# A change to a kernel

A Trainium2 kernel in Tile. Each change is traced through the code before it is run; then its result is given, and at the end why.

## The inputs

From the reference program:

~~~python
D_MODEL = 1024
BATCH = 1
SEQ = 1024
DEPTH = 1
MIX_WIDTH = D_MODEL
HEAD_DIM = 64
A_WIDTH = MIX_WIDTH // 2
B_WIDTH = MIX_WIDTH - A_WIDTH
A_GROUPS = A_WIDTH // HEAD_DIM
A_GROUP_DIM = A_WIDTH // A_GROUPS
B_HEADS = B_WIDTH // HEAD_DIM
CHUNK = 128
Q_BLOCK = 128
D_FF = ((8 * D_MODEL // 3 + 255) // 256) * 256
COL_A_U = 0
COL_A_V = COL_A_U + A_WIDTH
COL_B_Q = COL_A_V + A_WIDTH
COL_B_K = COL_B_Q + B_WIDTH
COL_B_V = COL_B_K + B_WIDTH
COL_B_F = COL_B_V + B_WIDTH
IN_COLS = COL_B_F + B_HEADS
RMS_EPS = 1e-6
LN_EPS = 1e-5
kernel_name = "hymba_gmlp_fox_hybrid_block"
_first_inputs = setup_inputs
_narrow_inputs = setup_inputs
~~~

The reference program's inputs, by name, type and shape:

~~~text
x: float32 [1, 1024, 1024]
pre_mix_gain: float32 [1, 1024]
w_in: float32 [1, 1024, 2568]
ln_v_gain: float32 [1, 512]
ln_v_bias: float32 [1, 512]
w_spatial: float32 [1, 8, 128, 128]
b_spatial: float32 [1, 8, 128]
b_forget: float32 [1, 8]
out_norm_a_gain: float32 [1, 512]
out_norm_b_gain: float32 [1, 512]
w_out: float32 [1, 1024, 1024]
post_mix_gain: float32 [1, 1024]
pre_ffn_gain: float32 [1, 1024]
w_ffn_in: float32 [1, 1024, 5632]
w_ffn_out: float32 [1, 2816, 1024]
post_ffn_gain: float32 [1, 1024]
~~~

## The kernel

This version passes the check below. Parts that the changes do not touch are left out, as marked.

~~~python
from contextlib import ExitStack
import concourse.bass as bass
import concourse.tile as tile
from concourse import mybir
from concourse._compat import with_exitstack
F32 = mybir.dt.float32
F32R = mybir.dt.float32r
AF = mybir.ActivationFunctionType
ALU = mybir.AluOpType
PSUM = bass.MemoryType.PSUM
P = 128
S = 1024
D = 1024
NT = S // P
KT = D // P
AW = 512
NH = 8
HD = 64
NPAIR = NH // 2
NG = 8
DFF = 2816
NF = DFF // P
RMS_EPS = 1e-6
LN_EPS = 1e-5
BIG = 3.0e38
CHUNKS = [1] + [2] * 9 + [3]
# ... lines 27 to 32 stand in the diff
    x = io["x"]
    def pool(name, side=None, space=None):
        kw = dict(name=name, bufs=1, reuse_waits="tile")
        if side is not None:
            kw["side"] = side
        if space is not None:
            kw["space"] = space
        return tc.tile_pool(**kw)
# ... lines 41 to 48 stand in the diff
        uid[0] += 1
        return const.tile([P, n], F32, tag=f"{tag}{n}", name=f"{tag}{n}_{uid[0]}", bufs=16 if n == 1 else 6)
    def stage(name):
        return const.tile([P, 1040], F32, tag="stage", name=name, bufs=3)
# ... lines 53 to 62 stand in the diff
        r = small()
        nc.gpsimd.tensor_tensor(out=r, in0=m, in1=mhalf, op=ALU.pow)
        return r
    def split(src, hi, lo, lo_eng=None):
        nc.scalar.copy(out=hi, in_=src)
        (lo_eng or nc.vector).tensor_tensor(out=lo, in0=src, in1=hi.bitcast(F32), op=ALU.subtract)
    def mm3(o, ah, al, bh, bl, first, last):
# ... lines 70 to 77 stand in the diff
            v = tp.rearrange("p (k t) -> p k t", t=P)
            split(v, hi[:, 4 * b:4 * b + 4, :], lo[:, 4 * b:4 * b + 4, :])
    def tok(t):
        return slice((t % 4) * P, (t % 4) * P + P)
    vs_cm = pool("vsp", side="right")
    vsp = vs_cm.__enter__()
    vs = [vsp.tile([P, NH, 2 * HD], F32R, tag=f"vs{t}", name=f"vs{t}") for t in range(NT)]
    ntp_cm = pool("ntp", side="right")
    ntp = ntp_cm.__enter__()
    nth = [ntp.tile([P, KT, 512], F32R, tag=f"nth{i}", name=f"nth{i}") for i in range(2)]
    ntl = [ntp.tile([P, KT, 512], F32R, tag=f"ntl{i}", name=f"ntl{i}") for i in range(2)]
    fp_cm = pool("fp", side="right")
    fp = fp_cm.__enter__()
    wp_cm = pool("wp")
    wp = wp_cm.__enter__()
    ap_cm = pool("apath")
    ap = ap_cm.__enter__()
    mixd = ap.tile([P, NT, AW], F32, tag="mixd", name="mixd")
    gv = ap.tile([P, AW], F32, tag="gv", name="gv")
    bv = ap.tile([P, AW], F32, tag="bv", name="bv")
    ga = ap.tile([P, AW], F32, tag="ga", name="ga")
# ... lines 99 to 101 left out
    xp_cm = pool("xp")
    xp = xp_cm.__enter__()
    def load_pair(src, width, name, k2, fine=False):
        raw = stage(f"raw_{name}_{k2}")[:, :2 * width].rearrange("p (a w) -> p a w", a=2)
        rows = src[k2 * 2 * P:(k2 + 1) * 2 * P, :].rearrange("(a p) w -> p a w", p=P)
        wh = wp.tile([P, 2, 520], F32R, tag="wch", name=f"wh_{name}_{k2}", bufs=WB)
        wl = wp.tile([P, 2, 520], F32R, tag="wcl", name=f"wl_{name}_{k2}", bufs=WB)
        if fine:
            for a in range(2):
                nc.sync.dma_start(out=raw[:, a, :], in_=rows[:, a, :])
                split(raw[:, a, :], wh[:, a, :width], wl[:, a, :width], nc.gpsimd if a else nc.vector)
        else:
            nc.sync.dma_start(out=raw, in_=rows)
            split(raw, wh[:, :, :width], wl[:, :, :width], nc.gpsimd if k2 % 2 else nc.vector)
        return [(wh[:, a, :], wl[:, a, :]) for a in range(2)]
# ... lines 117 to 159 stand in the diff
        if t + 2 < NT:
            xts[t + 2] = norm_load(t + 2)
        if t + 1 < NT:
# ... lines 163 to 172 stand in the diff
                nc.vector.tensor_tensor(out=fz[:, :, t], in0=o[:, 256:264], in1=bfb, op=ALU.add)
    xp_cm.__exit__(None, None, None)
    up_cm = pool("up")
    up = up_cm.__enter__()
    def ft(name):
        return fp.tile([P, NH * NT], F32, tag=name, name=name)
    z = fz.rearrange("p h t -> p (h t)")
    az, e, u1, d1, lf = ft("az"), ft("e"), ft("u1"), ft("d1"), ft("lf")
    ct = fp.tile([P, P], F32, tag="ct", name="ct")
    car = fp.tile([P, NH, NT], F32, tag="car", name="car")
    crow = fp.tile([P, P], F32, tag="crow", name="crow")
    def log_f():
        nc.vector.scalar_tensor_tensor(out=az, in0=z, scalar=-1.0, in1=z, op0=ALU.mult, op1=ALU.max)
        nc.scalar.activation(e, az, AF.Exp, scale=-1.0)
        nc.vector.tensor_scalar(out=u1, in0=e, scalar1=1.0, scalar2=None, op0=ALU.add)
        nc.scalar.activation(lf, u1, AF.Ln)
        nc.vector.tensor_scalar(out=d1, in0=u1, scalar1=-1.0, scalar2=None, op0=ALU.add)
        nc.vector.tensor_tensor(out=d1, in0=e, in1=d1, op=ALU.subtract)
        nc.vector.reciprocal(out=u1, in_=u1)
        nc.vector.tensor_tensor(out=d1, in0=d1, in1=u1, op=ALU.mult)
# ... lines 193 to 210 left out
    wv = load_chunk(io["w_av"], AW, "av")
    for dst, src in ((gv, "ln_v_gain"), (bv, "ln_v_bias"), (ga, "out_norm_a_gain")):
        nc.sync.dma_start(out=dst, in_=io[src].partition_broadcast(P))
    nc.sync.dma_start(out=bs, in_=io["b_spatial_t"])
    wsr = stage("wsr")[:, :NG * P].rearrange("p (g s) -> p g s", s=P)
    nc.sync.dma_start(out=wsr, in_=io["w_spatial_t"])
    nc.gpsimd.affine_select(out=wsr, in_=wsr, pattern=[[0, NG], [1, P]], base=0, channel_multiplier=-1,
                            compare_op=ALU.is_ge, fill=0.0)
    split(wsr, wsh, wsl, nc.gpsimd)
    log_f()
    vp = {}
    def gate_mix(j):
        vh, vl = vp[j]
        for b in range(4):
            o = bank("S", f"sg_{j}_{b}").rearrange("p (g c d) -> p g c d", c=4, d=HD)
            for g in range(2):
                gg = 2 * b + g
                cs = slice(gg * HD, (gg + 1) * HD)
                mm3(o[:, g], wsh[:, gg, :], wsl[:, gg, :], vh[:, :, cs], vl[:, :, cs], True, True)
            for g in range(2):
                gg = 2 * b + g
# ... lines 232 to 242 stand in the diff
        v = up.tile([P, AW], F32, tag="v", name=f"v_{t}", bufs=3)
        nc.scalar.activation(v, o, AF.Gelu)
        st = small(6, "bn")
        nc.vector.bn_stats(out=st, in_=v)
        mv = small(2, "mv")
        nc.vector.bn_aggr(out=mv, in_=st)
        r = rstd(mv[:, 1:2], 1.0, LN_EPS)
        nc.vector.scalar_tensor_tensor(out=v, in0=v, scalar=mv[:, 0:1], in1=gv, op0=ALU.subtract, op1=ALU.mult)
        nc.vector.scalar_tensor_tensor(out=v, in0=v, scalar=r, in1=bv, op0=ALU.mult, op1=ALU.add)
        if t % 4 == 0:
            vp[t // 4] = [up.tile([P, 4, AW], F32R, tag=f"v{s}", name=f"v{s}_{t}", bufs=1) for s in "hl"]
        vh, vl = vp[t // 4]
# ... lines 255 to 263 stand in the diff
        nc.scalar.activation(a, o, AF.Gelu)
        nc.vector.tensor_tensor(out=a, in0=a, in1=mixd[:, t, :], op=ALU.mult)
        ss = small()
        nc.scalar.activation(mixd[:, t, :], a, AF.Square, accum_out=ss)
        r = rstd(ss, AW, RMS_EPS)
        nc.vector.scalar_tensor_tensor(out=a, in0=a, scalar=r, in1=ga, op0=ALU.mult, op1=ALU.mult)
        nc.sync.dma_start(out=an_d[t * P:(t + 1) * P, :], in_=a)
    up_cm.__exit__(None, None, None)
    ap_cm.__exit__(None, None, None)
# ... lines 273 to 295 stand in the diff
            cbs[2 * p + h] = c
    def qk_steps(p):
        for h in range(2):
            qs[2 * p + h] = qk_tile("q", f"q_{p}_{h}", 4)
            k1s[2 * p + h] = qk_tile("k1", f"k1_{p}_{h}", 4)
        k2s[p] = qk_tile("k2", f"k2_{p}", 2)
        lo, hi = slice(0, HD), slice(HD, 2 * HD)
        for which in range(2):
            oo = [bank("mm", f"qk_{p}_{which}_{half}") for half in range(2)]
            for k in range(KT):
                w = qw[p, which, k // 2]
                for half in range(2):
                    mm3(oo[half], w[:, 0, k % 2, :], w[:, 1, k % 2, :], nth[half][:, k, :], ntl[half][:, k, :],
                        k == 0, k == KT - 1)
                    if k == KT - 1:
                        o = oo[half]
                        ts = slice(half * 512, half * 512 + 512)
                        if which == 0:
                            for h in range(2):
                                own, oth = (lo, hi) if h == 0 else (hi, lo)
                                qt = qs[2 * p + h]
                                nc.scalar.activation(qt[own, ts], o[own, :], AF.Copy, scale=-0.125)
                                nc.vector.scalar_tensor_tensor(out=qt[oth, ts], in0=o[own, :], scalar=-0.125,
                                                               in1=qt[own, ts].bitcast(F32), op0=ALU.mult,
                                                               op1=ALU.subtract)
                        else:
                            ka, kb = [k1s[2 * p + h][:, :].bitcast(F32) for h in range(2)]
                            split(o, k1s[2 * p][:, ts], k2s[p][:, ts])
                            nc.sync.dma_start(out=kb[lo, ts], in_=ka[hi, ts])
                            nc.sync.dma_start(out=kb[hi, ts], in_=ka[hi, ts])
                            nc.sync.dma_start(out=ka[hi, ts], in_=ka[lo, ts])
                    yield
            if p + 1 < NPAIR:
                qk_load(p + 1, which)
    class Block:
        def __init__(self, unit, i):
            self.u, self.i = unit, i
            self.n = (i + 1) * P
            self.nm = f"{unit.hh}_{i}"
        def prep(self):
            i, n, hh = self.i, self.n, self.u.hh
            self.sm = sm = at.tile([P, S], F32, tag="sm", name=f"sm_{self.nm}", bufs=SMB)
            nc.gpsimd.tensor_scalar(out=sm[:, :n], in0=cbs[hh][:, :n], scalar1=csq[:, hh * NT + i:hh * NT + i + 1],
                                    scalar2=1.0, op0=ALU.add, op1=ALU.mult)
            nc.gpsimd.affine_select(out=sm[:, i * P:n], in_=sm[:, i * P:n], pattern=[[-1, P]], base=0,
                                    channel_multiplier=1, compare_op=ALU.is_ge, fill=BIG)
        def scores(self):
            n, hh, sm = self.n, self.u.hh, self.sm
# ... lines 344 to 373 stand in the diff
                    pt = u.pt(j0 // 4)
                    jw = min(4, jn - j)
                    split(tp[:, j * P:(j + jw) * P].rearrange("p (j q) -> p j q", q=P), pt[0][:, :jw, qs_],
                          pt[1][:, :jw, qs_])
    class Unit:
        def __init__(self, p, m, h):
            self.p, self.m, self.h = p, m, h
            self.hh = 2 * p + h
            self.nm = f"{self.hh}_{m}"
            self.blocks = [Block(self, 2 * m), Block(self, 2 * m + 1)]
            self.pts = {}
        def pt(self, j4):
            if j4 not in self.pts:
                self.pts[j4] = [at.tile([P, 4, 2 * P], F32R, tag=f"pt{s}", name=f"pt{s}_{self.nm}_{j4}", bufs=PTB)
                                for s in "hl"]
            return self.pts[j4]
        def values(self):
            m, hh = self.m, self.hh
            o = bank("O", f"o_{self.nm}")
            for j in range(2 * m + 2):
                c0 = 0 if j <= 2 * m else P
                pth, ptl = [t[:, j % 4, c0:] for t in self.pt(j // 4)]
                if j == 0:
                    nc.tensor.matmul(o[:, :2 * P], vs[j][:, hh, :], pth, start=True, stop=False)
# ... lines 398 to 420 stand in the diff
                                  .rearrange("(r q) c -> q r c", q=P), in_=bt)
    wo_cm = pool("wo", side="right")
    woh, wol = [], []
    def load_wo(k):
        wo = wo_pool[0]
        raw = stage(f"woraw{k}")[:, :D]
# ... lines 427 to 461 stand in the diff
            order = [(3, 0), (0, 0), (3, 1), (0, 1), (2, 0), (1, 0), (2, 1), (1, 1)]
        else:
            order = [(0, 0), (3, 0), (0, 1), (3, 1), (1, 0), (2, 0), (1, 1), (2, 1)]
        units += [Unit(p, m, h) for m, h in order]
    blocks = [b for u in units for b in u.blocks]
    NB = len(blocks)
# ... lines 468 to 488 stand in the diff
        if n + 3 < NB:
            if (n + 3) % PB == 0 and n + 3 > 0:
                cb_load((n + 3) // PB)
# ... lines 492 to 545 stand in the diff
    n2p = n2_cm.__enter__()
    n2h = [n2p.tile([P, KT, 512], F32R, tag=f"n2h{i}", name=f"n2h{i}") for i in range(2)]
    n2l = [n2p.tile([P, KT, 512], F32R, tag=f"n2l{i}", name=f"n2l{i}") for i in range(2)]
    gu_cm = pool("gua")
    gu_pools = [gu_cm.__enter__()]
    mx_cm = pool("mix")
    mx = mx_cm.__enter__()
    gb = mx.tile([P, AW], F32, tag="gb", name="gb")
    junk = mx.tile([P, AW], F32, tag="junk", name="junk")
    gpm = mx.tile([P, D], F32, tag="gpm", name="gpm")
    gpf = mx.tile([P, D], F32, tag="gpf", name="gpf")
    nc.sync.dma_start(out=gpm, in_=io["post_mix_gain"].partition_broadcast(P))
    def vs_tile(slot, name):
# ... lines 559 to 585 stand in the diff
                                           op0=ALU.mult, op1=ALU.mult)
        nc.vector.tensor_tensor(out=xt, in0=xt, in1=tmp, op=ALU.add)
        nc.sync.dma_start(out=h_d[t * P:(t + 1) * P, :], in_=xt)
        s2 = small()
        nc.scalar.activation(tmp, xt, AF.Square, accum_out=s2)
        r = rstd(s2, D, RMS_EPS)
        nc.vector.scalar_tensor_tensor(out=tmp, in0=xt, scalar=r, in1=gpf, op0=ALU.mult, op1=ALU.mult)
        normed[t] = tmp
    def norm2_tr(t):
        transposed(lambda k: normed[t][:, k * P:(k + 1) * P], n2h[t // 4][:, :, tok(t)], n2l[t // 4][:, :, tok(t)],
                   f"n2{t}")
    gw = {}
    def gu_load(f):
        for which in range(2):
            raw = stage(f"graw_{f}_{which}")[:, :D].rearrange("p (k c) -> p k c", c=P)
            nc.sync.dma_start(out=raw, in_=io["w_gu"][which * NF + f])
            pl = gu_pools[f % 2]
            wh = pl.tile([P, KT, P], F32R, tag="gh", name=f"gh_{f}_{which}", bufs=2)
            wl = pl.tile([P, KT, P], F32R, tag="gl", name=f"gl_{f}_{which}", bufs=2)
            split(raw, wh, wl)
            gw[f, which] = (wh, wl)
    x_load(0)
    merge_start(2)
    nc.sync.dma_start(out=gb, in_=io["out_norm_b_gain"].partition_broadcast(P))
    nc.sync.dma_start(out=gpf, in_=io["pre_ffn_gain"].partition_broadcast(P))
    x_load(1)
# ... lines 612 to 625 stand in the diff
            norm2_tr(t - 1)
        if t == 4:
            gu_load(0)
    mx_cm.__exit__(None, None, None)
    wo_cm.__exit__(None, None, None)
    vs_cm.__exit__(None, None, None)
    ff_cm = pool("ffn")
# ... lines 633 to 638 stand in the diff
        for f in range(sum(CHUNKS[:c]), sum(CHUNKS[:c + 1])):
            if f > 0:
                gu_load(f)
            h_ = ff.tile([P, S], F32R, tag="fh", name=f"fh_{f}", bufs=3)
            l_ = ff.tile([P, S], F32R, tag="fl", name=f"fl_{f}", bufs=3)
# ... lines 644 to 651 stand in the diff
                if f == 0 and half == 0:
                    norm2_tr(NT - 1)
                s = ff.tile([P, 512], F32, tag="silu", name=f"silu_{f}_{half}", bufs=2)
                nc.scalar.activation(s, og, AF.Silu)
                fx = ff.tile([P, 512], F32, tag="fx", name=f"fx_{f}_{half}", bufs=2)
                nc.vector.tensor_tensor(out=fx, in0=ou, in1=s, op=ALU.mult)
                hs = slice(half * 512, half * 512 + 512)
                split(fx, h_[:, hs], l_[:, hs], nc.gpsimd)
            raw = stage(f"oraw_{f}")[:, :D]
            nc.sync.dma_start(out=raw, in_=io["w_ffn_out"][f * P:(f + 1) * P, :])
            wh = ff.tile([P, D], F32R, tag="oh", name=f"oh_{f}", bufs=3)
            wl = ff.tile([P, D], F32R, tag="ol", name=f"ol_{f}", bufs=3)
            split(raw, wh, wl)
            vh_.append(wh)
            vl_.append(wl)
        if c == 0:
            acc = [ff.tile([P, D], F32, tag=f"acc{t}", name=f"acc{t}") for t in range(NT)]
            gpo = ff.tile([P, D], F32, tag="gpo", name="gpo")
            nc.sync.dma_start(out=gpo, in_=io["post_ffn_gain"].partition_broadcast(P))
        for t in range(NT):
            ts = slice(t * P, (t + 1) * P)
            if c == NCH - 1:
# ... lines 674 to 680 stand in the diff
                for j in range(CHUNKS[c]):
                    mm3(o, fh[j][:, ts], fl[j][:, ts], vh_[j][:, cs], vl_[j][:, cs], j == 0, j == CHUNKS[c] - 1)
                if c == 0:
                    nc.scalar.copy(out=acc[t][:, cs], in_=o)
                else:
# ... lines 686 to 705 stand in the diff
def kernel(**inputs):
    import numpy as np
    import concourse.bacc as bacc
    from concourse.bass_utils import run_bass_kernel_spmd
    a = {k: np.asarray(v) for k, v in inputs.items()}
    w_in = a["w_in"][0]
    w_gu = a["w_ffn_in"][0]
    def tiles(w, n):
        return w.reshape(KT, P, n, P).transpose(2, 1, 0, 3)
    arrays = {
        "x": a["x"][0],
        "w_au": w_in[:, 0:512],
        "w_av": w_in[:, 512:1024],
        "w_qk": tiles(w_in[:, 1024:2048], 8),
        "w_bvf": w_in[:, 2048:2568],
        "w_spatial_t": a["w_spatial"][0].transpose(2, 0, 1),
        "b_spatial_t": a["b_spatial"][0].T,
        "w_out": a["w_out"][0],
        "w_gu": tiles(w_gu, 2 * NF),
# ... lines 725 to 731 left out
    io = {k[3:]: nc.dram_tensor(k, v.shape, mybir.dt.from_np(v.dtype), kind="ExternalInput").ap()
# ... lines 733 to 738 left out
~~~

## The check

Each version is built for the chip and then run in the instruction-level simulator with its race detector on. The run must end, and the outputs must be finite and agree with the reference within bounds. A version can fail by a data race, a semaphore race, a deadlock, NaN or inf, wrong values, a read of memory that it has not written, or a refusal by the build. The simulator fills memory that was never written with NaN and refuses most reads of bytes that still belong to an earlier tile. Tile gives a tile its slot at its first write; tiles of one tag take their slots in the order in which the code first writes them, while other ready work may be reordered; a deadlock over slots is found when the kernel is built.

## Change 1, to the kernel above

~~~diff
--- before.py
+++ after.py
@@ -27,6 +27,11 @@
 WB = 5
 SMB = 3
 PTB = 3
+FC = 2.0
+WOS = (0, 1, 2, 3, 6, 7, 8, 9)
+SA = 4
+SLOPE = 90
+LEAD = 10
 @with_exitstack
 def hybrid_block(ctx: ExitStack, tc: tile.TileContext, io: dict, out: bass.AP):
     nc = tc.nc
@@ -41,8 +46,13 @@
     const = ctx.enter_context(pool("const"))
     ps = ctx.enter_context(pool("ps", space=PSUM))
     dram = ctx.enter_context(pool("scr", space=bass.MemoryType.DRAM))
-    PSB = {"mm": 3, "S": 2, "T": 2, "O": 1}
+    PSB = {"mm": 2, "X": 1, "S": 2, "T": 2, "O": 1}
+    turn = {"mm3": 0, "T3": 0}
+    cycles = {"mm3": ("mm", "mm", "X"), "T3": ("T", "T", "X")}
     def bank(tag, name):
+        if tag in cycles:
+            turn[tag] += 1
+            tag = cycles[tag][turn[tag] % 3]
         return ps.tile([P, 512], F32, tag=tag, name=name, bufs=PSB[tag])
     uid = [0]
     def small(n=1, tag="st"):
@@ -53,10 +63,17 @@
     ident = const.tile([P, P], F32, tag="ident", name="ident")
     mhalf = const.tile([P, 1], F32, tag="mhalf", name="mhalf")
     csq = const.tile([P, NH * NT], F32, tag="csq", name="csq")
+    rsum = const.tile([P, NT, NH], F32, tag="rsum", name="rsum")
     an_d = dram.tile([S, AW], F32, tag="an_d", name="an_d")
     bo_d = dram.tile([S, AW], F32, tag="bo_d", name="bo_d")
     c_d = dram.tile([NH * NT, P], F32, tag="c_d", name="c_d")
     h_d = dram.tile([S, D], F32, tag="h_d", name="h_d")
+    def rstd2(ss):
+        m = small()
+        nc.vector.tensor_scalar(out=m, in0=ss[:, 0:1], scalar1=ss[:, 1:2], scalar2=RMS_EPS, op0=ALU.add, op1=ALU.add)
+        r = small()
+        nc.gpsimd.tensor_tensor(out=r, in0=m, in1=mhalf, op=ALU.pow)
+        return r
     def rstd(ss, n, eps):
         m = small()
         nc.vector.tensor_scalar(out=m, in0=ss, scalar1=1.0 / n, scalar2=eps, op0=ALU.mult, op1=ALU.add)
@@ -70,8 +87,8 @@
         nc.tensor.matmul(o, ah, bh, start=first, stop=False)
         nc.tensor.matmul(o, ah, bl, start=False, stop=False)
         nc.tensor.matmul(o, al, bh, start=False, stop=last)
-    def transposed(src, hi, lo, name):
-        for b in range(2):
+    def transposed(src, hi, lo, name, halves=(0, 1)):
+        for b in halves:
             tp = bank("T", f"tp_{name}_{b}")
             for j in range(4):
                 nc.tensor.transpose(tp[:, j * P:(j + 1) * P], src(4 * b + j), ident)
@@ -117,43 +134,53 @@
     def load_chunk(src, width, name):
         return [w for k2 in range(KT // 2) for w in load_pair(src, width, name, k2)]
     g1 = xp.tile([P, D], F32, tag="g1", name="g1")
+    spare = mixd.rearrange("p t c -> p (t c)")
     def norm_load(t):
         xt = xp.tile([P, D], F32, tag="x", name=f"x_{t}", bufs=2)
         nc.sync.dma_start(out=xt, in_=x[t * P:(t + 1) * P, :])
         return xt
-    def norm_scale(t, xt):
+    def norm_scale(t, xt, gain=None):
         ss = small()
-        junk = mixd.rearrange("p t c -> p (t c)")[:, (t % 2) * D:(t % 2 + 1) * D]
-        nc.scalar.activation(junk, xt, AF.Square, accum_out=ss)
+        nc.scalar.activation(spare[:, (t % 2) * D:(t % 2 + 1) * D], xt, AF.Square, accum_out=ss)
         r = rstd(ss, D, RMS_EPS)
-        nc.vector.scalar_tensor_tensor(out=xt, in0=xt, scalar=r, in1=g1, op0=ALU.mult, op1=ALU.mult)
+        for cs, g in gain or [(slice(0, D), g1)]:
+            nc.vector.scalar_tensor_tensor(out=xt[:, cs], in0=xt[:, cs], scalar=r, in1=g, op0=ALU.mult, op1=ALU.mult)
     def norm_tr(t, xt):
         transposed(lambda k: xt[:, k * P:(k + 1) * P], nth[t // 4][:, :, tok(t)], ntl[t // 4][:, :, tok(t)], f"n{t}")
-    def chunk_mm(o, w, t, c0, c1):
+    def chunk_steps(o, w, t, cs):
         for k in range(KT):
             wh, wl = w[k]
-            mm3(o, nth[t // 4][:, k, tok(t)], ntl[t // 4][:, k, tok(t)], wh[:, c0:c1], wl[:, c0:c1],
-                k == 0, k == KT - 1)
+            mm3(o, nth[t // 4][:, k, tok(t)], ntl[t // 4][:, k, tok(t)], wh[:, cs], wl[:, cs], k == 0, k == KT - 1)
+            yield
+    def chunk_mm(o, w, t):
+        for _ in chunk_steps(o, w, t, slice(0, AW)):
+            pass
+    g1_row = spare[0:1, 2 * D:3 * D]
+    nc.sync.dma_start(out=g1_row, in_=io["pre_mix_gain"].rearrange("(o d) -> o d", o=1))
     xts = {0: norm_load(0)}
-    nc.sync.dma_start(out=g1, in_=io["pre_mix_gain"].partition_broadcast(P))
+    ones = fp.tile([P, P], F32, tag="ones", name="ones")
+    nc.gpsimd.memset(ones, 1.0)
     nc.gpsimd.memset(mhalf, -0.5)
     nc.gpsimd.memset(ident, 1.0)
     nc.gpsimd.affine_select(out=ident, in_=ident, pattern=[[-1, P]], base=0, channel_multiplier=1,
                             compare_op=ALU.is_equal, fill=0.0)
-    norm_scale(0, xts[0])
-    wvf = load_pair(io["w_bvf"], 520, "bv", 0, True)
+    gain = []
+    for b in range(2):
+        cs = slice(b * 512, b * 512 + 512)
+        o = bank("S", f"g1_{b}")
+        nc.tensor.matmul(o, ones[0:1, :], g1_row[:, cs], start=True, stop=True)
+        gain.append((cs, o))
+    norm_scale(0, xts[0], gain)
+    norm_tr(0, xts[0])
+    wvf = [w for k2 in range(KT // 2) for w in load_pair(io["w_bvf"], 520, "bv", k2, True)]
+    for cs, o in gain:
+        nc.scalar.copy(out=g1[:, cs], in_=o)
     xts[1] = norm_load(1)
-    norm_tr(0, xts[0])
-    wvf += load_pair(io["w_bvf"], 520, "bv", 1, True)
-    wvf += load_pair(io["w_bvf"], 520, "bv", 2)
     norm_scale(1, xts[1])
-    wvf += load_pair(io["w_bvf"], 520, "bv", 3)
     fz = fp.tile([P, NH, NT], F32, tag="fz", name="fz")
     bfb = fp.tile([P, NH], F32, tag="bfb", name="bfb")
     nc.sync.dma_start(out=bfb, in_=io["b_forget"].partition_broadcast(P))
     tri = fp.tile([P, P], F32, tag="tri", name="tri")
-    ones = fp.tile([P, P], F32, tag="ones", name="ones")
-    nc.gpsimd.memset(ones, 1.0)
     nc.gpsimd.affine_select(out=tri, in_=ones, pattern=[[1, P]], base=0, channel_multiplier=-1,
                             compare_op=ALU.is_ge, fill=0.0)
     for t in range(NT):
@@ -163,10 +190,17 @@
             norm_tr(t + 1, xts[t + 1])
         if t + 2 < NT:
             norm_scale(t + 2, xts[t + 2])
+        oo = [bank("mm3", f"bv_{t}_{b}") for b in range(2)]
+        cols = (slice(0, 256), slice(256, 520))
+        parts = [chunk_steps(oo[b][:, :256 + 8 * b], wvf, t, cols[b]) for b in range(2)]
+        if t == 0:
+            for _ in range(KT):
+                for b in range(2):
+                    next(parts[b], None)
         for b in range(2):
-            o = bank("mm", f"bv_{t}_{b}")
-            w = 256 + 8 * b
-            chunk_mm(o[:, :w], wvf, t, 256 * b, 256 * b + w)
+            for _ in parts[b]:
+                pass
+            o = oo[b]
             hs = slice(4 * b, 4 * b + 4)
             split(o[:, :256].rearrange("p (h d) -> p h d", d=HD), vs[t][:, hs, :HD], vs[t][:, hs, HD:])
             if b == 1:
@@ -232,11 +266,11 @@
                 cs = slice(gg * HD, (gg + 1) * HD)
                 nc.scalar.activation(mixd[:, 4 * j:4 * j + 4, cs], o[:, g], AF.Identity, bias=bs[:, gg:gg + 1])
     for t in range(NT):
-        o = bank("mm", f"av_{t}")
-        chunk_mm(o, wv, t, 0, AW)
+        o = bank("mm3", f"av_{t}")
+        chunk_mm(o, wv, t)
         if t == 1:
             cum_sum()
-        if t == 2:
+        if t == 3:
             c_rows()
         if t == 4:
             gate_mix(0)
@@ -255,9 +289,23 @@
         split(v, vh[:, t % 4, :], vl[:, t % 4, :])
     fp_cm.__exit__(None, None, None)
     wu = load_chunk(io["w_au"], AW, "au")
+    q0_cm = pool("qk0", side="right")
+    q0 = q0_cm.__enter__()
+    qw, qraw = {}, [None]
+    def qk_raw(p, which):
+        raw = stage(f"qkraw_{p}_{which}")[:, :D].rearrange("p (k c) -> p k c", c=P)
+        nc.sync.dma_start(out=raw, in_=io["w_qk"][which * NPAIR + p])
+        return raw
+    def qk_split(raw, w, k2):
+        split(raw[:, 2 * k2:2 * k2 + 2, :], w[:, 0], w[:, 1], nc.gpsimd if k2 % 2 else nc.vector)
     for t in range(NT):
-        o = bank("mm", f"au_{t}")
-        chunk_mm(o, wu, t, 0, AW)
+        if t == 4:
+            qraw[0] = qk_raw(0, 0)
+            for k2 in range(2):
+                qw[0, 0, k2] = q0.tile([P, 2, 2, P], F32R, tag="qkw", name=f"qkw_0_0_{k2}", bufs=2)
+                qk_split(qraw[0], qw[0, 0, k2], k2)
+        o = bank("mm3", f"au_{t}")
+        chunk_mm(o, wu, t)
         if t == 0:
             gate_mix(1)
         a = up.tile([P, AW], F32, tag="v", name=f"u_{t}", bufs=3)
@@ -273,23 +321,25 @@
     wp_cm.__exit__(None, None, None)
     at_cm = pool("att")
     at = at_cm.__enter__()
-    qw, qs, k1s, k2s, cbs = {}, {}, {}, {}, {}
+    qs, k1s, k2s, cbs = {}, {}, {}, {}
     def qk_tile(tag, name, bufs):
         return at.tile([P, S], F32R, tag=tag, name=name, bufs=bufs)
     def cb_tile(name, dt=F32):
         return at.tile([P, S], dt, tag="cb", name=name, bufs=2)
     def osb_tile(name):
         return at.tile([P, 2 * P], F32, tag="osb", name=name, bufs=2)
-    def qk_load(p, which):
-        raw = stage(f"qkraw_{p}_{which}")[:, :D].rearrange("p (k c) -> p k c", c=P)
-        nc.sync.dma_start(out=raw, in_=io["w_qk"][which * NPAIR + p])
-        for k2 in range(KT // 2):
-            w = at.tile([P, 2, 2, P], F32R, tag="qkw", name=f"qkw_{p}_{which}_{k2}", bufs=4)
-            split(raw[:, 2 * k2:2 * k2 + 2, :], w[:, 0], w[:, 1], nc.gpsimd if k2 % 2 else nc.vector)
+    def qk_load(p, which, k2s_=range(KT // 2)):
+        if k2s_[0] != 2:
+            qraw[0] = qk_raw(p, which)
+        for k2 in k2s_:
+            w = (q0 if k2 < 2 else at).tile([P, 2, 2, P], F32R, tag="qkw", name=f"qkw_{p}_{which}_{k2}", bufs=2)
+            qk_split(qraw[0], w, k2)
             qw[p, which, k2] = w
+    cb0 = [cb_tile(f"cb_0_{h}") for h in range(2)]
+    osb0 = osb_tile("osb_first")
     def cb_load(p):
         for h in range(2):
-            c = cb_tile(f"cb_{p}_{h}")
+            c = cb_tile(f"cb_{p}_{h}") if p else cb0[h]
             g0 = (2 * p + h) * NT
             nc.sync.dma_start(out=c.rearrange("p (t n) -> p t n", n=P),
                               in_=c_d[g0:g0 + NT, :].rearrange("t n -> (t n)").partition_broadcast(P))
@@ -344,30 +394,26 @@
             own = slice(self.u.h * HD, self.u.h * HD + HD)
             ts = slice(self.i * P, n)
             np_ = (n + 511) // 512
-            mn = small(2, "mn")
+            m = BIG
             for j in range(np_):
                 ks = slice(j * 512, min(n, j * 512 + 512))
                 w = ks.stop - ks.start
                 o = bank("S", f"s_{self.nm}_{j}")
                 nc.tensor.matmul(o[:, :w], qs[hh][:, ts], k1s[hh][:, ks], start=True, stop=False)
                 nc.tensor.matmul(o[:, :w], qs[hh][own, ts], k2s[self.u.p][own, ks], start=False, stop=True)
-                nc.vector.tensor_tensor_reduce(out=sm[:, ks], in0=o[:, :w], in1=sm[:, ks], scale=1.0, scalar=BIG,
-                                               op0=ALU.add, op1=ALU.min, accum_out=mn[:, j:j + 1])
-            if np_ == 2:
-                m = small()
-                nc.vector.tensor_tensor(out=m, in0=mn[:, 0:1], in1=mn[:, 1:2], op=ALU.min)
-            else:
-                m = mn[:, 0:1]
+                least = small()
+                nc.vector.tensor_tensor_reduce(out=sm[:, ks], in0=o[:, :w], in1=sm[:, ks], scale=1.0, scalar=m,
+                                               op0=ALU.add, op1=ALU.min, accum_out=least)
+                m = least
             ssum = small()
             nc.scalar.activation(sm[:, :n], sm[:, :n], AF.Exp, bias=m, scale=-1.0, accum_out=ssum)
-            self.ri = small()
-            nc.vector.reciprocal(out=self.ri, in_=ssum)
+            nc.vector.reciprocal(out=rsum[:, self.i, hh:hh + 1], in_=ssum)
         def probs(self):
             i, u = self.i, self.u
             qs_ = slice((i % 2) * P, (i % 2) * P + P)
             for j0 in range(0, i + 1, 4):
                 jn = min(4, i + 1 - j0)
-                tp = bank("T", f"pt_{self.nm}_{j0}")
+                tp = bank("T3", f"pt_{self.nm}_{j0}")
                 for j in range(jn):
                     nc.tensor.transpose(tp[:, j * P:(j + 1) * P], self.sm[:, (j0 + j) * P:(j0 + j + 1) * P], ident)
                 for j in range(0, jn, 4):
@@ -398,23 +444,21 @@
                 nc.tensor.matmul(o[:HD, c0:2 * P], vs[j][:, hh, :HD], ptl, start=False, stop=False)
                 if j > 0:
                     nc.tensor.matmul(o[:, c0:2 * P], vs[j][:, hh, :], pth, start=False, stop=j == 2 * m + 1)
-            self.osb = osb_tile(f"osb_{self.nm}")
+            self.osb = osb_tile(f"osb_{self.nm}") if self is not units[0] else osb0
             nc.scalar.copy(out=self.osb, in_=o[:, :2 * P])
         def finish(self, bts):
             p, m, h = self.p, self.m, self.h
-            tp = bank("T", f"ot_{self.nm}")
+            tp = bank("T3", f"ot_{self.nm}")
             for r in range(2):
                 nc.tensor.transpose(tp[:, r * P:(r + 1) * P], self.osb[:, r * P:(r + 1) * P], ident)
             if (p, m) not in bts:
                 bts[p, m] = at.tile([P, 2, 2 * HD], F32, tag="bt", name=f"bt_{p}_{m}", bufs=3)
                 bts[p, m, "n"] = 0
             bt = bts[p, m]
-            for r in range(2):
-                ri = self.blocks[r].ri
-                dst = bt[:, r, h * HD:(h + 1) * HD]
-                nc.scalar.activation(dst, tp[:, r * P + HD:r * P + 2 * HD], AF.Copy, scale=ri)
-                nc.vector.scalar_tensor_tensor(out=dst, in0=tp[:, r * P:r * P + HD], scalar=ri, in1=dst,
-                                               op0=ALU.mult, op1=ALU.add)
+            tv = tp[:, :2 * P].rearrange("p (r c) -> p r c", r=2)
+            dst = bt[:, :, h * HD:(h + 1) * HD]
+            nc.scalar.copy(out=dst, in_=tv[:, :, HD:])
+            nc.vector.tensor_tensor(out=dst, in0=tv[:, :, :HD], in1=dst, op=ALU.add)
             bts[p, m, "n"] += 1
             if bts[p, m, "n"] == 2:
                 nc.sync.dma_start(out=bo_d[2 * m * P:(2 * m + 2) * P, 2 * p * HD:(2 * p + 2) * HD]
@@ -427,35 +471,38 @@
         nc.sync.dma_start(out=raw, in_=io["w_out"][k * P:(k + 1) * P, :])
         woh.append(wo.tile([P, D], F32R, tag=f"woh{k}", name=f"woh{k}"))
         wol.append(wo.tile([P, D], F32R, tag=f"wol{k}", name=f"wol{k}"))
-        for b in range(2):
-            cs = slice(b * 512, b * 512 + 512)
-            split(raw[:, cs], woh[k][:, cs], wol[k][:, cs], nc.gpsimd if b else nc.vector)
+        c0, c1 = slice(0, 512), slice(512, 1024)
+        split(raw[:, c0], woh[k][:, c0], wol[k][:, c0])
+        nc.scalar.copy(out=woh[k][:, c1], in_=raw[:, c1])
+        nc.gpsimd.tensor_tensor(out=wol[k][:, c1], in0=raw[:, c1], in1=woh[k][:, c1].bitcast(F32), op=ALU.subtract)
     merged = {}
-    def merge_load(t, tile_):
-        rows = slice(t * P, (t + 1) * P)
-        nc.sync.dma_start(out=tile_[:, :AW], in_=an_d[rows, :])
-        nc.sync.dma_start(out=tile_[:, AW:], in_=bo_d[rows, :])
-    def merge_norm(t, ab, mh, ml, gb, junk):
-        bt = ab[:, AW:]
+    def merge_a(t, a):
+        mh, ml = merged[t]
+        transposed(lambda k: a[:, k * P:(k + 1) * P], mh, ml, f"ma{t}", (0,))
+    def merge_norm(t, bt, gb, junk):
+        bv_ = bt.rearrange("p (h d) -> p h d", d=HD)
+        nc.gpsimd.tensor_tensor(out=bv_, in0=bv_, in1=rsum[:, t, :].unsqueeze(2).broadcast_to([P, NH, HD]), op=ALU.mult)
         ss = small()
         nc.scalar.activation(junk, bt, AF.Square, accum_out=ss)
         r = rstd(ss, AW, RMS_EPS)
         nc.vector.scalar_tensor_tensor(out=bt, in0=bt, scalar=r, in1=gb, op0=ALU.mult, op1=ALU.mult)
-        merged[t] = (mh, ml)
-    def merge_tr(t, ab):
+    def merge_b(t, bt):
         mh, ml = merged[t]
-        transposed(lambda k: ab[:, k * P:(k + 1) * P], mh, ml, f"m{t}")
+        transposed(lambda k: bt[:, (k - 4) * P:(k - 3) * P], mh, ml, f"mb{t}", (1,))
     mixo = {}
-    def mix_steps(t, tags):
+    def mix_part(t, dh, ks, tag):
         mh, ml = merged[t]
-        mixo[t] = []
-        for dh in range(2):
-            o = bank(tags[dh], f"mx_{t}_{dh}")
-            mixo[t].append(o)
-            cs = slice(dh * 512, dh * 512 + 512)
-            for k in range(KT):
-                mm3(o, mh[:, k, :], ml[:, k, :], woh[k][:, cs], wol[k][:, cs], k == 0, k == KT - 1)
-                yield
+        if ks[0] == 0:
+            mixo[t, dh] = bank(tag, f"mx_{t}_{dh}")
+        o = mixo[t, dh]
+        cs = slice(dh * 512, dh * 512 + 512)
+        for k in ks:
+            mm3(o, mh[:, k, :], ml[:, k, :], woh[k][:, cs], wol[k][:, cs], k == 0, k == KT - 1)
+            yield
+    KA, KB, KALL = range(0, 4), range(4, 8), range(8)
+    def mix_chain(parts):
+        for part in parts:
+            yield from mix_part(*part)
     units = []
     for p in range(NPAIR):
         if p < NPAIR - 1:
@@ -468,21 +515,27 @@
     PB = NB // NPAIR
     wo_pool = []
     bts = {}
-    qk_load(0, 0)
+    qk_load(0, 0, (2, 3))
     qk_load(0, 1)
     for _ in qk_steps(0):
         pass
     cb_load(0)
-    fill, done, total = iter(()), 0, 0
-    ab = {}
-    def pump(frac):
+    def qk_stream():
+        for p in range(1, NPAIR):
+            yield from qk_steps(p)
+    fill, done = qk_stream(), 0
+    def pump(upto):
         nonlocal done
-        while done < min(total, int(frac * total)):
+        while done < upto:
             next(fill, None)
             done += 1
-    cost = [b.i + 2.0 for b in blocks]
-    whole = sum(cost[:PB - 2])
+    QS = 4 * KT
+    cost = [b.i + FC for b in blocks]
     last = (NPAIR - 1) * PB
+    whole = sum(cost[:last])
+    def pace(m, part):
+        x = (sum(cost[:m]) + part * cost[m]) / whole
+        return min((NPAIR - 1) * QS, int(x * SLOPE + min(LEAD, 100 * x)))
     for n in range(-3, NB + 1):
         m = n + 2
         p, s = divmod(m, PB)
@@ -492,54 +545,59 @@
             blocks[n + 3].prep()
         if 0 <= m < NB:
             if s == 0:
-                for _ in fill:
-                    pass
-                done = 0
-                if p + 1 < NPAIR:
-                    fill, total = qk_steps(p + 1), 4 * KT
-                else:
-                    ntp_cm.__exit__(None, None, None)
-                    wo_pool.append(wo_cm.__enter__())
-                    fill, total = iter(()), 0
+                pump(p * QS)
+            if m == last:
+                q0_cm.__exit__(None, None, None)
+                ntp_cm.__exit__(None, None, None)
+                wo_pool.append(wo_cm.__enter__())
             blocks[m].scores()
         if last <= m:
             s = m - last
-            if s < 8:
-                load_wo(s)
+            if s in WOS:
+                load_wo(WOS.index(s))
+            if s == 0:
+                ab = qk_tile("k1", "ab", 4)[:, :].bitcast(F32)
+                ab2 = [ab[:, :AW], ab[:, AW:]]
+                for t in range(2):
+                    nc.sync.dma_start(out=ab2[t], in_=an_d[t * P:(t + 1) * P, :])
+                tiles = [qk_tile(*a)[:, :].rearrange("p (k t) -> p k t", t=P)
+                         for a in (("q", "mh_0", 4), ("q", "ml_0", 4), ("k1", "mh_1", 4), ("k2", "ml_1", 2))]
+                merged[0], merged[1] = tiles[:2], tiles[2:]
+                gbt, junk = [at.tile([P, 2, 2, P], F32R, tag="qkw", name=nm, bufs=2).rearrange("p a b c -> p (a b c)")
+                             .bitcast(F32) for nm in ("gb_att", "junk_att")]
+                nc.sync.dma_start(out=gbt, in_=io["out_norm_b_gain"].partition_broadcast(P))
+            if s in (2, 3):
+                merge_a(s - 2, ab2[s - 2])
+            if s == SA:
+                fill, done = mix_chain([(0, 0, KA, "mm"), (0, 1, KA, "mm"), (1, 0, KA, "mm")]), 0
             if s == 9:
-                gbt = qk_tile("q", "gb_att", 4)[:, :].bitcast(F32)
-                nc.sync.dma_start(out=gbt[:, :AW], in_=io["out_norm_b_gain"].partition_broadcast(P))
                 for t in range(2):
-                    ab[t] = qk_tile("k1", f"ab_{t}", 4)[:, :].bitcast(F32)
-                    merge_load(t, ab[t])
-            def parts(tiles):
-                return [t[:, :].rearrange("p (k t) -> p k t", t=P) for t in tiles]
-            if s == 11:
-                merge_norm(0, ab[0], *parts([qk_tile("q", "mh_0", 4), qk_tile("k2", "ml_0", 2)]), gbt[:, :AW],
-                           gbt[:, AW:])
-            if s == 13:
-                merge_tr(0, ab[0])
-                fill, total, done = mix_steps(0, ("mm", "mm")), 2 * KT, 0
-            if s == 15:
-                merge_norm(1, ab[1], *parts([cb_tile("mh_1", F32R), cb_tile("ml_1", F32R)]), gbt[:, :AW],
-                           gbt[:, AW:])
-            if s == 17:
-                merge_tr(1, ab[1])
-            if s > 13:
-                pump((s - 13) / 5)
+                    nc.sync.dma_start(out=ab2[t], in_=bo_d[t * P:(t + 1) * P, :])
+            if s in (11, 12):
+                merge_norm(s - 11, ab2[s - 11], gbt, junk)
+            if s in (13, 14):
+                merge_b(s - 13, ab2[s - 13])
+            if s == 14:
+                for _ in fill:
+                    pass
+                fill, done = mix_chain([(0, 0, KB, None), (0, 1, KB, None), (1, 0, KB, None)]), 0
+            if SA <= s < 14:
+                pump((s - SA + 1) * 12 // (14 - SA))
+            if s >= 14:
+                pump((s - 13) * 12 // 5)
         elif m >= 0:
-            pump((sum(cost[p * PB:m]) + 0.5 * cost[m]) / whole)
+            pump(pace(m, 0.5))
         if 0 <= n + 1 < NB:
             blocks[n + 1].probs()
         if 0 <= m < last:
-            pump(sum(cost[p * PB:m + 1]) / whole)
+            pump(pace(m, 1.0))
         if n >= 0 and n % 2 == 1:
             units[n // 2].values()
         if n >= 2 and n % 2 == 0:
             units[n // 2 - 1].finish(bts)
     for _ in fill:
         pass
-    for _ in mix_steps(1, ("mm", "S")):
+    for _ in mix_part(1, 1, KALL, "S"):
         pass
     at_cm.__exit__(None, None, None)
     n2_cm = pool("n2p")
@@ -559,27 +617,24 @@
         return vsp.tile([P, NH, 2 * HD], F32R, tag=f"vs{slot}", name=name)
     def flat(t):
         return t.rearrange("p a b -> p (a b)").bitcast(F32)
-    xts = {}
+    xts, ab = {}, {}
     def merge_start(t):
-        ab[t] = flat(vs_tile(2 + t % 2, f"ab_{t}"))
-        merge_load(t, ab[t])
-    def merge(t):
-        k = 4 + 2 * (t % 2)
-        merge_norm(t, ab[t], vs_tile(k, f"mh_{t}")[:, :, :], vs_tile(k + 1, f"ml_{t}")[:, :, :], gb, junk)
+        a = ab[t] = flat(vs_tile(2 + t % 2, f"ab_{t}"))
+        rows = slice(t * P, (t + 1) * P)
+        nc.sync.dma_start(out=a[:, :AW], in_=an_d[rows, :])
+        nc.sync.dma_start(out=a[:, AW:], in_=bo_d[rows, :])
     def x_load(t):
         xts[t] = flat(vs_tile(t % 2, f"xt_{t}"))
         nc.sync.dma_start(out=xts[t], in_=x[t * P:(t + 1) * P, :])
     normed = {}
     def mix_tail(t):
-        oo, xt = mixo[t], xts[t]
+        oo, xt = [mixo[t, dh] for dh in range(2)], xts[t]
         tmp = stage(f"tmp_{t}")[:, :D]
         ss = small(2, "sq")
         for dh in range(2):
             cs = slice(dh * 512, dh * 512 + 512)
-            nc.scalar.activation(tmp[:, cs], oo[dh], AF.Square, accum_out=ss[:, dh:dh + 1])
-        s1 = small()
-        nc.vector.tensor_tensor(out=s1, in0=ss[:, 0:1], in1=ss[:, 1:2], op=ALU.add)
-        r = rstd(s1, D, RMS_EPS)
+            nc.scalar.activation(tmp[:, cs], oo[dh], AF.Square, scale=D ** -0.5, accum_out=ss[:, dh:dh + 1])
+        r = rstd2(ss)
         for dh in range(2):
             cs = slice(dh * 512, dh * 512 + 512)
             nc.vector.scalar_tensor_tensor(out=tmp[:, cs], in0=oo[dh], scalar=r, in1=gpm[:, cs],
@@ -612,14 +667,17 @@
     merge_start(3)
     for t in range(NT):
         if t >= 2:
-            for _ in mix_steps(t, ("mm", "S")):
+            for _ in mix_chain([(t, 0, KALL, "mm"), (t, 1, KALL, "S")]):
                 pass
         if t + 2 < NT:
-            merge(t + 2)
+            merge_norm(t + 2, ab[t + 2][:, AW:], gb, junk)
         mix_tail(t)
         if t + 2 < NT:
             x_load(t + 2)
-            merge_tr(t + 2, ab[t + 2])
+            k = 4 + 2 * (t % 2)
+            merged[t + 2] = (vs_tile(k, f"mh_{t + 2}"), vs_tile(k + 1, f"ml_{t + 2}"))
+            merge_a(t + 2, ab[t + 2])
+            merge_b(t + 2, ab[t + 2][:, AW:])
         if t + 4 < NT:
             merge_start(t + 4)
         if t >= 1:
@@ -633,6 +691,14 @@
     ff = ff_cm.__enter__()
     gu_pools.append(ff)
     NCH = len(CHUNKS)
+    tails = []
+    def ffn_tail(ts, ht, ss, y):
+        r = rstd2(ss)
+        for dh in range(2):
+            cs = slice(dh * 512, dh * 512 + 512)
+            nc.vector.scalar_tensor_tensor(out=ht[:, cs], in0=y[:, cs], scalar=r, in1=ht[:, cs],
+                                           op0=ALU.mult, op1=ALU.add)
+            nc.sync.dma_start(out=out[ts, cs], in_=ht[:, cs])
     acc = gpo = None
     for c in range(NCH):
         fh, fl, vh_, vl_ = [], [], [], []
@@ -644,8 +710,8 @@
             fh.append(h_)
             fl.append(l_)
             for half in range(2):
-                og = bank("mm", f"g_{f}_{half}")
-                ou = bank("mm", f"u_{f}_{half}")
+                og = bank("mm3", f"g_{f}_{half}")
+                ou = bank("mm3", f"u_{f}_{half}")
                 for o, (wh, wl) in ((og, gw[f, 0]), (ou, gw[f, 1])):
                     for k in range(KT):
                         mm3(o, wh[:, k, :], wl[:, k, :], n2h[half][:, k, :], n2l[half][:, k, :], k == 0, k == KT - 1)
@@ -674,7 +740,7 @@
                 ht = stage(f"ht_{t}")[:, :D]
                 nc.sync.dma_start(out=ht, in_=h_d[ts, :])
                 ss = small(2, "sq")
-                ys = []
+                y = gu_pools[0].tile([P, D], F32, tag="gh", name=f"y_{t}", bufs=2)
             for dh in range(2):
                 cs = slice(dh * 512, dh * 512 + 512)
                 o = bank("S", f"fo_{c}_{t}_{dh}")
@@ -686,20 +752,14 @@
                     nc.vector.tensor_tensor(out=acc[t][:, cs], in0=o, in1=acc[t][:, cs], op=ALU.add)
                 if c == NCH - 1:
                     s = ff.tile([P, 512], F32, tag="silu", name=f"sq_{t}_{dh}", bufs=2)
-                    nc.scalar.activation(s, acc[t][:, cs], AF.Square, accum_out=ss[:, dh:dh + 1])
-                    y = ff.tile([P, 512], F32, tag="fx", name=f"y_{t}_{dh}", bufs=2)
-                    eng = nc.vector if t == NT - 1 else nc.gpsimd
-                    eng.tensor_tensor(out=y, in0=acc[t][:, cs], in1=gpo[:, cs], op=ALU.mult)
-                    ys.append(y)
+                    nc.scalar.activation(s, acc[t][:, cs], AF.Square, scale=D ** -0.5, accum_out=ss[:, dh:dh + 1])
+                    eng = nc.vector if t == NT - 1 and dh == 1 else nc.gpsimd
+                    eng.tensor_tensor(out=y[:, cs], in0=acc[t][:, cs], in1=gpo[:, cs], op=ALU.mult)
             if c == NCH - 1:
-                s1 = small()
-                nc.vector.tensor_tensor(out=s1, in0=ss[:, 0:1], in1=ss[:, 1:2], op=ALU.add)
-                r = rstd(s1, D, RMS_EPS)
-                for dh in range(2):
-                    cs = slice(dh * 512, dh * 512 + 512)
-                    nc.vector.scalar_tensor_tensor(out=ht[:, cs], in0=ys[dh], scalar=r, in1=ht[:, cs],
-                                                   op0=ALU.mult, op1=ALU.add)
-                    nc.sync.dma_start(out=out[ts, cs], in_=ht[:, cs])
+                tails.append((ts, ht, ss, y))
+                if t > 0:
+                    ffn_tail(*tails[t - 1])
+    ffn_tail(*tails[NT - 1])
     ff_cm.__exit__(None, None, None)
     gu_cm.__exit__(None, None, None)
     n2_cm.__exit__(None, None, None)
~~~

### Trace

1. Hunks in order.
- Constants FC, WOS, SA, SLOPE and LEAD are added.
- PSUM tags become mm 2, X 1, S 2, T 2, O 1. `bank` rotates "mm3" and "T3" through X.
- `rsum` and `rstd2` are added, and `transposed` gains `halves`.
- The opening takes the gain by a one-row matmul into two S banks. The bv loop opens two banks per t.
- The av and au loops use "mm3", and `c_rows` moves to t == 3. Pool q0 holds half of tag qkw.
- cb0 and osb0 are made first in pool att.
- `scores` chains its minimum and writes `rsum`. `finish` drops the scale.
- `load_wo` uses scalar.copy for its second half. The merge is split into a and b parts, and the mix into KA/KB parts.
- The fill becomes one stream paced by `pace`. The last pair gets a new schedule.
- The merge loop and the FFN tail are rewritten; y uses tag gh of pool gua.

2. PSUM total: 2+1+2+2+1 = 8 tiles of 512 fp32, one bank each, which is all eight. For mm3 in the bv loop, turn 1 gives mm, 2 X, 3 mm, 4 mm, 5 X, 6 mm. At t=0 the pair is mm, X; at t=1 mm, mm; at t=2 X, mm. A pair never needs two X. At t=0 the two chains interleave, each in its own bank, so one chain's start flag cannot clear the other's written-bits (the Trainium skill's PSUM page makes the region one bank). Closed.

3. Opening: who writes `g1_row`? `nc.sync.dma_start(out=g1_row` fills partition 0 of mixd columns 2048 to 3071; `norm_scale` scribbles only on columns 0 to 2047. `ones` is memset before the matmul, and `tri` still reads it later. The S banks g1_0 and g1_1 are read by `norm_scale(0)` as the only PSUM input of a VectorE instruction, then copied to g1 before `norm_scale(1)`. No S tile is needed before `gate_mix` in the printed lines. Column slices 0:256 and 256:520 fit outputs 256 and 264 wide, and `o[:, 256:264]` still finds the forget columns in bank b=1. `c_rows` is left out, and its body cannot be judged.

4. qkw: q0 has two slots of 2 KiB and att two, where att had four. `qk_load(0, 0, (2, 3))` skips the reload because `k2s_[0]` is 2, and `qraw[0]` still holds raw_0_0; no other stage tile is asked for in between. `qk_load(0, 1)` waits for the which=0 matmuls, which need nothing from it. q0 closes before ntp, the right-side stack order.

5. Attention space, in bytes: vs 32768, ntp 65536, q0 4096; const about 14.6 K (stage 12480, ident 512, csq 256, rsum 256, mhalf and smalls); att = cb 8192 + osb 2048 + qkw 4096 + q 16384 + k1 16384 + k2 8192 + sm 12288 + pt 24576 + bt 3072 = 95232. The sum is about 212256 against about 212,800. The qkw bytes only moved, `rsum` adds 256 and tag mn leaves, up to 192, so growth is under about 250. In the au loop q0's 4096 follows fp's exit; fp's printed tiles held about 3872. Left 2144+12480+41600+about 30750+22528 plus right 102400 is about 211900. Both fit.

6. Pump count: `yield` is inside the half loop, so one pair is 2×8×2 = 32 steps = QS. `pump(p * QS)` at s=0 therefore brings pair p's last split and DMAs before `scores`. Does the pace overrun the four q slots? At the end of pair 0, x is about 1/3, giving 30+10 = 40, pair 2's step 8. Its first q write comes at k=7, about step 47, so x is about 0.41, inside pair 1 when pair 0's scores are already traced. Pair 3's comes at 79, x about 0.77, past pair 1. No inversion.

7. Scores: `scalar=m` is BIG, then the [P, 1] `least` of the first piece; accum_out then carries the minimum of both. The pointer scalar is fp32 in SBUF, which the Trainium skill's VectorE page allows. `rsum[:, self.i, hh:hh + 1]` is row block i, head hh, and `merge_norm` multiplies by `rsum[:, t, :]` broadcast over 64, on GpSimd with SBUF operands only. The unnormalised sum is at most about 1024 times a value, which is finite. `finish` copies tv's upper half and adds the lower, one PSUM input.

8. Last pair. At s=0, q gives mh_0 and ml_0, k1 gives ab and mh_1, k2 gives ml_1: the slots of pair 2, whose scores are past. `gb_att` and `junk_att` follow the final qkw tiles. Is bo_d ready at s=9? The order is (0,0),(3,0),(0,1): unit 26 finishes at n=54, m=56, s=8, so its DMA is traced before the read. WOS gives woh 0 to 3 by s=3, before SA=4, and 4 to 7 by s=9, before KB at 14. The writes to `rsum` for rows 0 and 1 of head 7 come at s=4 and 5.

9. Do three held "mm" accumulators fit two slots? `mix_chain([(0, 0, KA, "mm"), (0, 1, KA, "mm"), (1, 0, KA, "mm")])` asks for a third while the first two stay open until `mix_tail(0)`. So (1,0) cannot start where it is written. Does anything needed for `mix_tail(0)` depend on (1,0)? KB of (0,0) and (0,1) read mh_0, ml_0 and woh; they are other ready work on TensorE and may go ahead, as separate tiles. `mix_tail(0)` needs x (slot vs0, free after values), a stage tile, smalls, and `gpm`.

10. `gpm` lies over the closed att pool. Taking addresses in tile() order, n2p is 0–64 K, gua 64–80 K, gb 80–82, junk 82–84, gpm 84–88, gpf 88–92. In att: cb 0–8, osb to 10, qkw to 14, q to 30, k1 to 46, k2 to 54, sm to 66, pt to 90, bt to 93. So gpm meets pt tiles, done with the last `values`, not mh_1 (k1) or ml_1 (k2). `reuse_waits="tile"` makes the wait per tile. `merge_norm(2)` before it, with gb and junk, also lands on pt. After the two scalar_tensor_tensor reads in `mix_tail(0)`, the mm slots free, (1,0) runs KA then KB, and `mix_tail(1)` follows. n2l, which does overlie mh_1, is first written by norm2_tr(0), traced after `mix_tail(1)`. No cycle, only delay; this rests on the layout and on per-tile waits.

11. X in attention: T3 tiles are read at once by `split` or `finish`, and nothing long-lived sits in X, since the mix uses "mm" and "S".

12. Merge loop: `vs_tile(k, ...)` is [P, 8, 128], and merge_a uses indices 0–3, merge_b (k-4). Slots 4 to 7 alternate by parity.

13. FFN tail: y is 4 KiB in gh (two slots). y_t needs y_{t-2}, which `ffn_tail` releases while t-1 is traced; ht has three stage slots. `scale=D ** -0.5` squares to 1/D, so `rstd2`'s sum plus epsilon is the mean. The last tail follows the loop.

14. Weighing: the arithmetic, indices and first writes hold. The riskiest access is the third "mm" accumulator, closed by `reuse_waits="tile"` and by the independence of KB from it. If that reading of the slots is wrong, a deadlock at build comes first. The forecast is a pass.

Verdict before the run: it passes the check (chance of passing: 66 in 100).

### Result

The version deadlocked.

~~~text
DeadlockException: Deadlock detected!
Tile mx_1_0_4389 (needed by I-4390, InstMatmult from kernel.py::87) is waiting for a slot of tag 'mm' of pool 'ps' (bufs=2); all of that tag's slots are held by mx_0_0_4070, mx_0_1_4249.
Tile xt_2_4745 (needed by I-4746, InstDMACopy from kernel.py::628) is waiting for a slot of tag 'vs0' of pool 'vsp' (bufs=1); all of that tag's slots are held by xt_0_4706.
Tile ab_4_4763 (needed by I-4764, InstDMACopy from kernel.py::624) is waiting for a slot of tag 'vs2' of pool 'vsp' (bufs=1); all of that tag's slots are held by ab_2_4708.
Tile xt_3_4793 (needed by I-4794, InstDMACopy from kernel.py::628) is waiting for a slot of tag 'vs1' of pool 'vsp' (bufs=1); all of that tag's slots are held by xt_1_4713.
Tile ab_5_4811 (needed by I-4812, InstDMACopy from kernel.py::624) is waiting for a slot of tag 'vs3' of pool 'vsp' (bufs=1); all of that tag's slots are held by ab_3_4715.
If the tiles on a line above must be live at the same time, raise bufs= for their tag or give some of them another tag.
  line 795, in kernel: with tile.TileContext(nc) as tc:
~~~

## Trying a fix

The message's first line has `mx_1_0` waiting for tag 'mm' (bufs=2), held by `mx_0_0` and `mx_0_1`. The `mix_chain` call at `s == SA` opens all three with "mm", while the new `PSB` cut mm from 3 to 2. The first two accumulators are read only in `mix_tail(0)`, traced after the whole chain. Step 9 saw the third request but counted on later TensorE work passing it; the build did not get through. The lines for `xt_2`, `ab_4`, `xt_3` and `ab_5` wait on tiles that the merge loop has yet to release. One repair is to give `mx_1_0` its own bank. All eight are allotted, so X is the candidate, but "T3" rotates through X and must stop before `mx_1_0` holds it, or `probs` and `finish` would wait behind it.

~~~diff
--- before.py
+++ after.py
@@ -570,5 +570,6 @@
                 merge_a(s - 2, ab2[s - 2])
             if s == SA:
-                fill, done = mix_chain([(0, 0, KA, "mm"), (0, 1, KA, "mm"), (1, 0, KA, "mm")]), 0
+                cycles["T3"] = ("T", "T", "T")
+                fill, done = mix_chain([(0, 0, KA, "mm"), (0, 1, KA, "mm"), (1, 0, KA, "X")]), 0
             if s == 9:
                 for t in range(2):
~~~

The chain now holds two mm banks and X; `mx_1_1` takes one of two S banks, so the PSUM total stays eight. From `s == SA` the T3 tiles use only the two T banks and are read promptly. Earlier X tiles are released by then, and the FFN's "mm3" asks for X after `mix_tail(1)`. The remaining risk is a second fault that the deadlock hid, in the reused att slots or the pools laid over them. Chance of passing: 85 in 100.

The patched version passed the check.

The pass confirms that two mm banks plus X end the deadlock; the patched version was not run on a chip. The patch cures the fault. Its cost is that `mx_1_0` waits for the last transposes that used X, and that from `s == SA` the transposes of the last pair share the two T banks. No other printed line needs the same change.

## Why change 1 failed

The rule, from the message and the code: an accumulator beyond the slots of its tag can start only if the readers that free a slot can run without it. Before the change three mm slots existed, and `mix_steps(1, ("mm", "S"))` opened its accumulators after those of t = 0, so at most three mm tiles were open.

The blocked matmul did not stop all of TensorE. In the message `xt_0` already holds slot vs0, which only the last `values` frees, so that later work had passed the blocked matmul. Yet `merge_norm(2)`, which needs no mix result, did not lead to the release of its input. It needs `gb` and `junk`, as `mix_tail(0)` needs `gpm`, all in pool `mix`, opened after `att` closed. Likely that space waits for `att` tiles such as `mh_1` and `ml_1`, which the blocked matmuls still have to read. The message does not name this edge.

On a chip. The build stops while the instructions are being ordered, so no program exists and nothing reaches a chip.

The trace in hindsight. Step 9 found the right line and the right count, three open tiles in two slots. Its claim that other TensorE work may go ahead agrees with the message. Step 10 then closed the question: "No cycle, only delay; this rests on the layout and on per-tile waits." That conclusion was false, and step 14 repeated it when it called the third "mm" accumulator closed.

That layout was assumed. The addresses came from the order of tile() calls, and `reuse_waits="tile"` was given a meaning that no printed line states. On that sum `gb`, `junk` and `gpm` lie over `pt` tiles only and nothing stops; the first result shows that the argument fails somewhere, and no run tells whether in the sum or in the meaning.

What the code did show: `mix_tail(0)`, the only release of the two slots, stands after `at_cm.__exit__` and reads a tile of a pool opened later, while the blocked `mx_1_0` still has `att` tiles to read. Step 14 named this access as the riskiest and still forecast a pass. Step 11 was right that X held nothing for long, so X could serve in the patched version once T3 left it.

To carry over. When a change leaves partial sums open across a schedule, count the open tiles per PSUM tag against `bufs`. If the count exceeds it, follow the readers that free a slot, and treat a reader that uses a pool opened after the blocked work's pool closes as a likely cycle unless printed code fixes the addresses.
